# A change to a kernel

A Trainium2 kernel in Tile. Each change is traced through the code before it is run; then its result is given, and at the end why.

## The inputs

From the reference program:

~~~python
D_MODEL = 1024
BATCH = 1
SEQ = 256
DEPTH = 4
N_MIXERS = 3
HEAD_DIM = 64
ROT_DIM = HEAD_DIM // 4
ROPE_THETA = 500000.0
NORM_EPS = 1e-6
D_FF = 4 * D_MODEL
DIFF_HEADS = D_MODEL // (2 * HEAD_DIM)
DIFF_QK_WIDTH = DIFF_HEADS * 2 * HEAD_DIM
DIFF_V_DIM = 2 * HEAD_DIM
DIFF_IN = 2 * DIFF_QK_WIDTH + DIFF_HEADS * DIFF_V_DIM
DENSE_Q_BLOCK = 128
MOBA_HEADS = D_MODEL // HEAD_DIM
MOBA_BLOCK = 256
MOBA_TOPK = 3
MOBA_Q_CHUNK = 32
MOBA_IN = 3 * MOBA_HEADS * HEAD_DIM
SWA_HEADS = D_MODEL // HEAD_DIM
SWA_KV_HEADS = SWA_HEADS // 8
SWA_WINDOW = 128
SWA_Q_BLOCK = SWA_WINDOW
SWA_IN = (SWA_HEADS + 2 * SWA_KV_HEADS) * HEAD_DIM
N_DIFF = (DEPTH + 2) // 3
N_MOBA = (DEPTH + 1) // 3
N_SWA = DEPTH // 3
kernel_name = "hybrid_diff_moba_swa_sink_trunk"
_drawn_inputs = setup_inputs
def setup_inputs(seed: int = 0) -> dict:
    key = jax.random.key(seed)
    ks = jax.random.split(key, 24)
    f32 = jnp.float32
    nrm = lambda k, shape, scale: jax.random.normal(k, shape, f32) * scale
    x = jax.random.normal(ks[0], (BATCH, SEQ, D_MODEL), f32)
    positions = jnp.broadcast_to(jnp.arange(SEQ, dtype=jnp.int32)[None, :], (BATCH, SEQ))
    return {
        "x": x,
        "positions": positions,
        "attn_norm_g": 1.0 + nrm(ks[1], (DEPTH, D_MODEL), 0.02),
        "mlp_norm_g": 1.0 + nrm(ks[2], (DEPTH, D_MODEL), 0.02),
        "diff_w_in": nrm(ks[3], (N_DIFF, D_MODEL, DIFF_IN), D_MODEL ** -0.5),
        "diff_w_out": nrm(ks[4], (N_DIFF, DIFF_HEADS * DIFF_V_DIM, D_MODEL), (DIFF_HEADS * DIFF_V_DIM) ** -0.5),
        "diff_lam_q1": nrm(ks[5], (N_DIFF, HEAD_DIM), 0.1),
        "diff_lam_k1": nrm(ks[6], (N_DIFF, HEAD_DIM), 0.1),
        "diff_lam_q2": nrm(ks[7], (N_DIFF, HEAD_DIM), 0.1),
        "diff_lam_k2": nrm(ks[8], (N_DIFF, HEAD_DIM), 0.1),
        "diff_subln_g": 1.0 + nrm(ks[9], (N_DIFF, DIFF_V_DIM), 0.02),
        "moba_w_in": nrm(ks[10], (N_MOBA, D_MODEL, MOBA_IN), D_MODEL ** -0.5),
        "moba_w_out": nrm(ks[11], (N_MOBA, MOBA_HEADS * HEAD_DIM, D_MODEL), (MOBA_HEADS * HEAD_DIM) ** -0.5),
        "swa_w_in": nrm(ks[12], (N_SWA, D_MODEL, SWA_IN), D_MODEL ** -0.5),
        "swa_b_in": nrm(ks[13], (N_SWA, SWA_IN), 0.02),
        "swa_sinks": nrm(ks[14], (N_SWA, SWA_HEADS), 0.5),
        "swa_w_out": nrm(ks[15], (N_SWA, SWA_HEADS * HEAD_DIM, D_MODEL), (SWA_HEADS * HEAD_DIM) ** -0.5),
        "mlp_w_up": nrm(ks[16], (DEPTH, D_MODEL, D_FF), D_MODEL ** -0.5),
        "mlp_w_down": nrm(ks[17], (DEPTH, D_FF, D_MODEL), 0.5 * D_FF ** -0.5),
        "final_norm_g": 1.0 + nrm(ks[18], (D_MODEL,), 0.02),
    }
def setup_inputs(seed=0):
    import zlib
    import numpy as np
    out = dict(_drawn_inputs(seed))
    spreads = {}
    factors = {'mlp_norm_g': 3.19,
     'diff_subln_g': 3.591,
     'swa_b_in': 24.706,
     'swa_sinks': 20.581,
     'final_norm_g': 8.299}
    for name, (base, spread) in spreads.items():
        noise = np.random.default_rng([zlib.crc32(name.encode()), seed]).standard_normal(out[name].shape)
        drawn = base * np.exp(spread * noise) if base else spread * noise
        out[name] = __import__('jax').numpy.asarray(drawn.astype(out[name].dtype))
    for name, factor in factors.items():
        out[name] = (out[name] * factor).astype(out[name].dtype)
    return out
~~~

## The kernel

This version passes the check below. Parts that the changes do not touch are left out, as marked.

~~~python
import math
from contextlib import ExitStack
import numpy as np
import concourse.bass as bass
import concourse.tile as tile
from concourse import bass_isa, mybir
from concourse._compat import with_exitstack
from concourse.masks import make_identity
F32 = mybir.dt.float32
F32R = mybir.dt.float32r
I32 = mybir.dt.int32
AF = mybir.ActivationFunctionType
OP = mybir.AluOpType
AX = mybir.AxisListType
P = 128
D = 1024
S = 256
NT = S // P
DEPTH = 4
FF = 4096
HD = 64
# ... lines 22 to 25 left out
RAW = 4
SPLIT = 3
# ... lines 28 to 40 left out
def f(ap):
    return ap.bitcast(F32)
class Task:
    def __init__(self, engine, cost, do, after, lag, rank, take, order, name):
        self.lag, self.rank, self.order, self.name, self.ways = lag, rank, order, name, {engine: (cost, do)}
        self.after, self.take, self.gives, self.done = [x for x in after if x is not None], take or {}, [], 0.0
def after(x, engine):
    return x.lag if x.engine != engine else OWN if engine in ("DVE", "ACT") else 0.0
class Plan:
    def __init__(self, room):
        self.tasks, self.room, self.now, self.named = [], room, None, 0
    def add(self, engine, cost, do, after=(), lag=None, rank=1, take=None, named=True):
        lag = {"PE": 0.2, "POOL": 0.08}.get(engine, 0.13) if lag is None else lag
        t = Task(engine, cost, do, after, lag, rank, take, len(self.tasks), self.named if named else None)
        self.tasks.append(t)
        self.named += named
        return t
    def give(self, name, tasks, holder, i=0):
        back = [name, holder, i, len(tasks)]
        for t in tasks:
            t.gives.append(back)
    def forth(self, key):
        tokens = {k: [(0.0, x) for x in ids] for k, ids in self.room.items()}
        waits, ready, free, given = [len(t.after) for t in self.tasks], {}, {}, {}
        self.progress = 0.0
        def open_(t):
            t.from_ = {e: max([0.0] + [x.end + after(x, e) for x in t.after]) for e in t.ways}
            t.main = next(iter(t.ways))
            for engine in t.ways:
                ready.setdefault(engine, []).append(t)
# ... lines 71 to 117 left out
    def back(self, last):
        waits, ready, free, held = [len(t.before) for t in self.tasks], {}, {}, [0.0] * len(self.tasks)
# ... lines 120 to 151 left out
        last, found = self.forth(self.first_key), []
# ... lines 153 to 159 left out
        for self.now in sorted(self.tasks, key=lambda t: t.start):
            self.now.ways[self.now.engine][1]()
class Ordered:
    def __init__(self, tc, engine):
        self.tc, self.engine = tc, engine
# ... lines 165 to 170 left out
def trunk(ctx: ExitStack, tc: tile.TileContext, xT, gains, lams, swa_row, fng, weights, out):
    nc = tc.nc
    V, A, G, T = (Ordered(tc, x) for x in (nc.vector, nc.scalar, nc.gpsimd, nc.tensor))
    cst = ctx.enter_context(tc.tile_pool(name="cst", bufs=1))
    tiny = ctx.enter_context(tc.tile_pool(name="tiny", bufs=2))
    sb = ctx.enter_context(tc.tile_pool(name="sb", bufs=2))
    ps = ctx.enter_context(tc.tile_pool(name="ps", bufs=4, space=bass.MemoryType.PSUM))
    def bank(name, i=0):
        j = plan.now.got["wk"][i] if plan.now else 0
        return ps.tile([P, 512], F32, tag=f"wk{j}", name=name, bufs=1)
    def two_banks(name):
        return ps.tile([P, 2, 512], F32, tag="acc", name=name, bufs=2)
    def room(j, shape, name, dt=F32):
        return sb.tile(shape, dt, tag=f"slot{j}", name=name, bufs=1)
    def r3(n):
        return lambda t: t.rearrange("p (a b) -> p a b", a=n)
    plan = Plan({"wk": range(4), "acc": range(2), "raw": range(RAW), "w": range(SPLIT), "e": (4, 5),
                 "et": (6, 7, 12, 13), "q": (2, 3), "o": range(2), "ns": range(2), "sq": range(2)})
    add, give = plan.add, plan.give
    def act(n, do, after=(), more=0.0, **kw):
        return add("ACT", 0.105 + 0.00083 * n + more, do, after, **kw)
    def dve(n, do, after=(), more=0.0, **kw):
        return add("DVE", 0.072 + 0.00104 * n + more, do, after, **kw)
    PSUM, SCALED, SUMMED = -0.04, 0.09, 0.19
    def either(costs, to_act, to_dve, after=(), **kw):
# ... lines 196 to 199 left out
        A.activation(o, x, AF.Copy, scale=scale)
    def on_dve(o, x, scale):
        V.tensor_scalar(o, x, scale, None, op0=OP.mult)
    def pe(cost, do, after=(), rank=1, **kw):
        return add("PE", cost, do, after, rank=rank, **kw)
    main = [None, 0.0]
    def product(cost, do, after, take=None, named=True):
        main[0] = t = pe(cost, do, [*after, main[0]], 2, take=take, named=named)
        main[1] += cost
        t.done = main[1]
        return t
    def matmul(o, lhsT, rhs, start, stop):
        T.matmul(o, lhsT, rhs, start=start, stop=stop, skip_group_check=True)
    def transpose(o, x):
        T.transpose(o, x, ident)
    def mm3(o, lh, ll, rh, rl, start, stop):
        matmul(o, lh, rh, start, False)
# ... lines 217 to 245 stand in the diff
            s = slice(*self.cuts[h:h + 2])
            V.tensor_tensor(self.tiles["wlo"][:, s], self.tiles["raw"][:, s], f(self.tiles["whi"][:, s]), op=OP.subtract)
        def at(self, w, n, k):
            return r3(n)(self.tiles[("whi", "wlo")[w]])[:, k]
# ... lines 250 to 255 stand in the diff
        return pieces[-1]
    def release(x):
        give("w", [main[0]], x.hi[0])
    hT = [cst.tile([P, 512], F32, name=f"hT{j}") for j in range(4)]
    xv = xT.rearrange("(b p) t -> p b t", p=P)
    gn = cst.tile([P, 2 * DEPTH * 8 + 2 + NT], F32, name="gn")
    gv = gn[:, :2 * DEPTH * 8].rearrange("p (k l b) -> p k l b", k=2, l=DEPTH)
    sg = gn[:, 2 * DEPTH * 8:2 * DEPTH * 8 + 2]
    posi = gn[:, 2 * DEPTH * 8 + 2:].bitcast(I32)
    h_ready = [None] * 8
    def load_x(after):
        d = sum(x is not None for x in h_ready)
# ... lines 268 to 305 left out
    def rotary_tables():
        last = [add("GIVEN", 3.3, lambda: None, lag=0.0)]
        def tiny_op(do, more=0.05):
            last[:] = [dve(0, do, last, more, rank=4)]
        def small(do, more=0.0):
# ... lines 311 to 314 left out
        lo = cst.tile([P, NT, 8], F32, name="an_lo")
# ... lines 316 to 318 left out
        part = cst.tile([P, NT, 8], F32, name="turns_part")
        for turn, bits in ((2.0 ** 16 * math.pi, 10), (2.0 * math.pi, 9), (2.0 * math.pi, 20)):
            E, step = (G, small) if bits == 10 else (V, tiny_op)
            def less(x, c, E=E, step=step):
                if E is V:
                    step(lambda: V.scalar_tensor_tensor(x, q, -c, x, op0=OP.mult, op1=OP.add))
                else:
                    step(lambda: G.tensor_scalar(part, q, -c, None, op0=OP.mult))
                    step(lambda: G.tensor_tensor(x, x, part, op=OP.add))
# ... lines 328 to 344 left out
        tiny_op(lambda: V.scalar_tensor_tensor(ab, an, -1.0, an, op0=OP.mult, op1=OP.max))
        tiny_op(lambda: V.tensor_scalar(ab, ab, -1.0, math.pi / 2, op0=OP.mult, op1=OP.add))
        def sines():
            A.activation(sn, an, AF.Sin)
            A.activation(cc[:, :, 0:8], ab, AF.Sin)
        last[:] = [add("ACT", 1.6, sines, last, rank=4)]
        tiny_op(lambda: V.tensor_copy(cc[:, :, 8:16], cc[:, :, 0:8]))
        tiny_op(lambda: V.tensor_scalar(nsn, sn, -1.0, None, op0=OP.mult))
        return last[0]
    def lambdas(after):
        lam_init = [0.8 - 0.6 * math.exp(-0.3 * i) for i in (0, 3)]
        st = {}
        def load():
# ... lines 358 to 364 stand in the diff
        def last():
            V.tensor_tensor(nlam, st["ls"][:, 1], st["ls"][:, 0], op=OP.subtract)
            for s in range(2):
                V.tensor_scalar(nlam[:, s:s + 1], nlam[:, s:s + 1], -lam_init[s], None, op0=OP.add)
                V.tensor_scalar(sg[:, s:s + 1], sg[:, s:s + 1], 1.0 - lam_init[s], None, op0=OP.mult)
        a = add("DMA", 0.8, load, [after], lag=6.5)
        a = dve(512, first, [a], 0.2, rank=4)
        a = act(4, lambda: A.activation(st["ls"], st["ls"], AF.Exp), [a], 1.2, rank=4)
        return dve(0, last, [a], 0.4, rank=4)
    def rsqrt(y, x, n):
        t = tiny.tile([P, n], F32, tag="nw", name="nw", bufs=6)
        V.tensor_scalar(y.bitcast(I32), x.bitcast(I32), -0.5, 1597463007.0, op0=OP.mult, op1=OP.add)
        for _ in range(3):
            V.tensor_tensor(t, y, y, op=OP.mult)
# ... lines 379 to 381 left out
    class Normed:
        def __init__(self, gain):
            self.gain, self.both, self.acc = gain, [None] * 4, None
            self.x, self.r = (cst.tile([P, NT], F32, name=f"{x}{next(norms)}") for x in ("nx", "nr"))
            self.hi, self.lo, self.last = [None] * 8, [None] * 8, None
        def part(self, d, after, on_vector=False):
            j, b = d // 2, d % 2
            def high():
                if self.both[j] is None:
                    self.both[j] = sb.tile([P, 2, 2, S], F32R, tag=f"hg{j}", name=f"hg{j}", bufs=1)
                A.activation(self.both[j][:, b, 0], hT[j][:, S * b:S * b + S], AF.Copy, scale=self.gain[:, d:d + 1])
# ... lines 393 to 403 left out
        def sum(self, j, after, rank=1):
            st = {}
            def square():
                if j == 0:
                    self.acc = sb.tile([P, 512], F32, tag="acc2", name="acc2", bufs=1)
# ... lines 409 to 421 left out
        def row(self, rank=1):
            def do():
                self.s = sb.tile([P, S], F32, tag="rows", name="rows", bufs=1)
                G.partition_all_reduce(self.s, self.acc[:, :S], P, bass_isa.ReduceOp.add)
            held = add("DVE", 0.84, lambda: None, [self.last], lag=-0.84, rank=rank)
            return add("POOL", 1.95, do, [self.last, held], rank=rank)
        def column(self, rank=1):
            x = self.x
            def do():
                s = self.s.rearrange("p (t m) -> p t m", t=NT)
                V.tensor_tensor(s, s, ident[:, None, :].to_broadcast([P, NT, P]), op=OP.mult)
                V.tensor_reduce(x, s, axis=AX.X, op=OP.add)
                V.tensor_scalar(x, x, 1.0 / D, EPS, op0=OP.mult, op1=OP.add)
            return x, dve(512, do, [self.row(rank)], 0.48, rank=rank)
        def column_by_products(self):
            x = self.x
            st = {}
            def do():
                st["p"] = bank("p_sum")
                for t in range(NT):
                    matmul(st["p"][:, P * t:P * t + P], self.acc[:, P * t:P * t + P], ones, True, True)
            def done():
# ... lines 444 to 449 left out
        def factor(self, by_products):
# ... lines 451 to 454 left out
    PRODUCTS = ((0, 0), (1, 0), (0, 1))
    STEPS = (0.2267, 0.12)
    def proj(n, width):
        st, last = {}, []
# ... lines 459 to 465 left out
    def projected(n, w, st, ks, width=512, order=PRODUCTS):
        per, done = 2048 // width, []
        for at, (t, k, a, b) in enumerate((t, k, a, b) for k in ks for a, b in order for t in range(NT)):
            def do(t=t, k=k, a=a, b=b):
                if not st:
                    st["p"] = two_banks("p_in")
                matmul(st["p"][:, t, :width], n.both[k // 2][:, k % 2, a, P * t:P * t + P], w.at(b, per, k % per),
                       k + a + b == 0, k == 7 and (a, b) == order[-1])
# ... lines 474 to 476 left out
    def first_two(n):
        made, st, done, order = [], ({}, {}), ([], []), PRODUCTS[::2] + PRODUCTS[1:2]
        def load(y, h, parts, last):
            return add("DMA", 3.4 / parts, lambda: made[y].load(h, parts), last, lag=2.0, take={"raw": 1} if h == 0 else None)
        loads, last = [[] for _ in range(4)], []
# ... lines 482 to 487 left out
        for h in range(4):
            last = [load_x(last)]
            last = [load(2, h, 4, last)]
            loads[2] += last
        for h in range(2):
            last = [load(3, h, 2, last)]
            loads[3] += last
        for y in range(4):
            made.append(piece(parts=len(loads[y]), loads=loads[y], **{"cuts": (0, 512, 1024, 1536, 2048)} if y < 3 else {}))
        for k in range(4):
            for y in range(2):
                done[y].extend(projected(n, made[y], st[y], [k], order=order))
                if k == 3:
                    release(made[y])
        for y in range(2):
            done[y].extend(projected(n, made[2 + y], st[y], range(4, 8), order=order))
# ... lines 504 to 511 stand in the diff
        V.tensor_tensor(tb[:, :, :, 8:16], x[:, :, :, 0:8],
                        sn[:, :, None, :].to_broadcast([P, NT, nsub, 8]), op=OP.mult)
        V.tensor_tensor(x[:, :, :, 0:16], ta, tb, op=OP.add)
    def roped(x, nsub, after):
        return dve(96 * nsub, lambda: rope(x[0].rearrange("p t (s e) -> p t s e", e=HD), nsub), after, 0.34)
    COLS = (slice(1, 1 + P), slice(1 + P, 1 + 3 * P))
    def scores(q, k, both, mask, sinks, sums_of, after, begin=None):
        st = {}
        def products():
            st["p"] = [bank("p_s0"), bank("p_s1", 1)]
            (qh, ql), (kh, kl) = q(), k()
            for t, n in ((1, S), (0, P)):
                o = st["p"][t][:, :2 * n].rearrange("p (h m) -> p h m", h=2)
                a = slice(P * t, P * t + P)
# ... lines 526 to 531 left out
        first = pe(0.85 if both else 1.07, products, after, take={"wk": 2, "e": 1})
# ... lines 533 to 561 left out
        st = {}
        def do():
            st["p"] = bank("p_t")
            for j in range(3):
                transpose(st["p"][:, P * j:P * j + P], e()[:, 1 + P * j:1 + P * j + P])
# ... lines 567 to 571 left out
    class Keys:
        def __init__(self, both, after):
# ... lines 574 to 587 left out
        st = {}
        def do():
            st["p"] = bank("p_qk")
            for b in range(n):
                for t in range(NT):
                    transpose(st["p"][:, S * b + P * t:S * b + P * t + P], src(b, t))
        a = pe(0.225 * n, do, after, take={"wk": 1})
        return (lambda: st["p"][:, :S * n].rearrange("p (b m) -> p b m", m=S)), a
    class Queries:
        def __init__(self, both, src, after):
            p, a = turn(src, 2, after)
            def high():
                j = plan.now.got["q"][0]
                self.high = sb.tile([P, 2, S], F32R, tag=f"u{j - 2}", name="qh", bufs=1)
                self.both = room(j, [P, 2, 2, S], "qhl", F32R)
                A.activation(self.high, p(), AF.Copy, scale=0.125)
# ... lines 604 to 619 left out
        def high():
            for h, s in enumerate(HALVES):
                A.activation(keys.tiles[0][s, :n, h, :], p()[s], AF.Copy)
# ... lines 623 to 629 left out
        hi = add("ACT", 0.36 + 0.0017 * S * n, high, [a])
        lo = dve(2 * S * n, low, [hi], 0.3)
# ... lines 632 to 634 left out
        def __init__(self, slot):
            self.slot, self.parts, self.l0, self.et, self.ready, self.turn = slot, [None] * 8, {}, {}, {}, {}
# ... lines 637 to 673 left out
                ss = st["ss"] = tiny.tile([P, 2 * NT], F32, tag="ss", name="ss")
# ... lines 675 to 681 left out
                V.scalar_tensor_tensor(st["ss"], st["ss"], 1.0 / P, el, op0=OP.mult, op1=OP.add)
# ... lines 683 to 694 left out
            def high():
                st["both"] = room(14 + g, [P, 2, 2, S], "oo", F32R)
                A.activation(st["both"][:, :, 0], r3(2)(st["q"]), AF.Copy, scale=gain)
            def low():
                V.scalar_tensor_tensor(st["both"][:, :, 1], r3(2)(st["q"]), gain, f(st["both"][:, :, 0]),
                                       op0=OP.mult, op1=OP.subtract)
# ... lines 701 to 716 left out
        def __init__(self, mask, sinks):
            self.parts, self.mask, self.sinks, self.et, self.ready, self.turn = [None] * 8, mask, sinks, {}, {}, {}
# ... lines 719 to 761 left out
            def high():
                st["both"] = room(14 + g, [P, 2, 2, S], "oo", F32R)
                A.activation(st["both"][:, :, 0], r3(2)(st["p"]), AF.Copy)
            def low():
                V.tensor_tensor(st["both"][:, :, 1], r3(2)(st["p"]), f(st["both"][:, :, 0]), op=OP.subtract)
# ... lines 767 to 784 left out
        for at, c in enumerate((0, 1, "v", 2, 3, "v")):
# ... lines 786 to 822 left out
    def windowed(n, r, keys):
        st = {}
        def load():
# ... lines 826 to 829 left out
        loaded = add("DMA", 2.0, load, [main[0]], lag=2.0)
        negated = dve(0, lambda: V.tensor_scalar(st["rest"][:, 272:288], st["rest"][:, 256:272], -1.0, None, op0=OP.mult),
                      [loaded])
        class Sinks:
            def __init__(self, b):
                self.b = b
# ... lines 836 to 839 left out
        for c, (width, other, pairs) in enumerate(((512, S, (0,)), (256, 0, (1,)), (512, 0, (2, 3)))):
            p, last, begin = proj(n, width)
            got, tile = [], [lambda: room(0, [P, NT, 512], "vkq"), lambda: sb.tile([P, NT, S], F32, tag="o", name="qn"),
# ... lines 843 to 870 left out
    def joined(o, p, after):
        st = {}
        def cross():
            st["c"] = r3(2)(sb.tile([P, 512], F32, tag="cross", name="cross"))
            A.activation(st["c"], p()[..., S:], AF.Copy)
        a = act(512, cross, after, PSUM, rank=-1)
        return dve(512, lambda: V.tensor_tensor(o(), p()[..., :S], st["c"], op=OP.add), [a], 0.1, rank=-1)
    def out_proj(parts, n):
        banks, adds, begins = {}, [], []
        for g in range(4):
# ... lines 881 to 884 left out
            for a, d in order:
                def do(a=a, d=d, w=w, g=g):
                    if d // 4 not in banks:
                        banks[d // 4] = two_banks(f"p_d{d // 4}")
                    c, x = slice(P * d, P * d + P), parts[2 * g + a][2]
                    mm3(banks[d // 4][:, d // 2 % 2, S * (d % 2):S * (d % 2) + S], w.at(0, 2, a)[:, c], w.at(1, 2, a)[:, c],
                        x(0), x(1), g + a + d % 2 == 0, g + a == 4)
                t = product(0.36, do, [*parts[2 * g + a][:2], w.ready(0, 2, a), w.ready(1, 2, a)],
                            {"acc": 1} if g + a == 0 and d % 4 == 0 else None)
                if g + a == 0 and d % 4 == 0:
                    begins.append(t)
                if g == 3 and a and d % 4 == 3:
                    for j in (d // 2 - 1, d // 2):
                        s = dve(512, lambda j=j: V.tensor_tensor(hT[j], banks[j // 2][:, j % 2], hT[j], op=OP.add), [t],
                                rank=3)
                        adds.append(s)
                        n.part(2 * j, [s])
                        n.part(2 * j + 1, [s])
# ... lines 903 to 910 stand in the diff
            turn = (0, 1) if g % 2 == 0 else (1, 0)
            order = [(b, part, k) for part in turn for b in range(2) for k in range(8)]
            if g == 0:
                order = [(b, part, 4 * q + k) for q in range(2) for part in turn for k in range(4) for b in range(2)]
            for at, (b, part, k) in enumerate(order):
                def do(b=b, part=part, k=k, w=w, st=st, turn=turn):
                    if not st:
# ... lines 918 to 930 stand in the diff
                V.scalar_tensor_tensor(st["u"], st["t"], 0.0, st["t"], op0=OP.max, op1=OP.mult)
            def high(st=st, g=g):
                st["both"] = room(g, [P, 2, 2, S], "uu", F32R)
# ... lines 934 to 944 stand in the diff
            st = {}
            def to():
                st["y"] = sb.tile([P, 512], F32, tag="y", name="y")
                return r3(2)(st["y"])
            def scaled():
                V.tensor_tensor(r3(2)(st["y"]), r3(2)(st["y"]), row[0][:, None, :].to_broadcast([P, 2, S]), op=OP.mult)
                V.tensor_tensor(hT[j], st["y"], hT[j], op=OP.add)
            a = joined(to, p, [last])
            s = dve(1024, scaled, [a, row[1]], 0.2)
            n.part(2 * j, [s])
            n.part(2 * j + 1, [s])
            n.sum(j, [s])
            give("acc", [a], begin)
        for d in range(8):
            if d % 2 == 0:
                st = {}
            for h in range(2):
                w = piece()
                for part, k in ((part, k) for part in ((0, 1), (1, 0))[h] for k in range(16)):
                    def do(d=d, h=h, k=k, part=part, w=w, st=st):
                        if not st:
                            st["p"] = two_banks("p_down")
                        block_step(st["p"][:, d % 2], w.at(part, 16, k), us[16 * h + k][1](), part,
                                   h + k + part == 0, h == 1 and part == 0 and k == 15)
                    at = d % 2 + h + k + part
                    t = product(STEPS[part], do, [us[16 * h + k][0], w.ready(part, 16, k)], {"acc": 1} if at == 0 else None)
                    begin = t if at == 0 else begin
# ... lines 972 to 974 left out
    def stream_by_tokens():
        res, squares, last = [], [], None
        ends = main[0]
        def turns(x):
            if x == 0:
                res.extend(room(16 + t, [P, D], f"res{t}") for t in range(NT))
            squares.append(sb.tile([P, 2, 512], F32, tag=f"hg{2 + x}", name="squares", bufs=1))
            for j in range(2):
                V.transpose(squares[x][:, j], hT[2 * x + j])
        def moved(x, a):
            of = squares[x][32 * a:32 * a + 32].rearrange("p j (b t q k) -> p t q (j b) k", b=2, t=NT, q=4)
            for t in range(NT):
                for q in range(4):
                    to = res[t][32 * q:32 * q + 32, 512 * x:512 * x + 512].rearrange("p (c a k) -> p a c k", c=4, a=4)
                    A.activation(to[:, a], of[:, t, q], AF.Copy)
# ... lines 990 to 998 stand in the diff
        x = cst.tile([P, NT], F32, name="fx")
        r = cst.tile([P, NT], F32, name="fr")
        last = []
        def load():
            last.extend(sb.tile([P, D], F32, tag=f"hg{t}", name=f"last{t}", bufs=1) for t in range(NT))
            st["grow"] = sb.tile([P, D], F32, tag="hg2", name="grow", bufs=1)
            nc.sync.dma_start(st["grow"], bcast(fng, D))
        loaded = add("DMA", 1.0, load, [factor[1], res[1]], lag=2.0)
        squares, gained, ends_of = {0: [], 1: []}, {0: [], 1: []}, {}
# ... lines 1008 to 1014 stand in the diff
                             accum_out=ss[:, t, part:part + 1])
            a = dve(hi - lo, scaled, [*after, res[1], loaded], 0.15)
            ends_of[t] = [a]
            if hi - lo > S or lo % 512 == 0:
                squares[t].append(act(hi - lo, square, [a], SUMMED))
            else:
                plan.named += 1
            gained[t].append(dve(hi - lo, lambda: V.tensor_tensor(
                last[t][:, lo:hi], res[0][t][:, lo:hi], st["grow"][:, lo:hi], op=OP.mult), [a]))
            return a
        def gathered(t, p, after):
            def do():
                y = res[0][t][:, 512:]
                V.scalar_tensor_tensor(y, p(), factor[0][:, t:t + 1], y, op0=OP.mult, op1=OP.add)
            return dve(512, do, [after, res[1]], 0.15, named=False)
        def send(t):
            o = slice(t, t + 1)
            rows = slice(P * t, P * t + P)
# ... lines 1033 to 1043 left out
            def left():
                A.activation(last[t][:, :384], last[t][:, :384], AF.Copy, scale=r[:, o])
                A.dma_start(out[rows, :384], last[t][:, :384])
            def right():
                V.tensor_scalar(last[t][:, 384:], last[t][:, 384:], r[:, o], None, op0=OP.mult)
                nc.sync.dma_start(out[rows, 384:], last[t][:, 384:])
            a = dve(0, mean, squares[t][:2], 0.05)
            if t:
                a = dve(256, rest, [a, *ends_of[t]], 0.15, named=False)
            a = add("POOL", 0.55, power, [a])
            if t:
                act(384, left, [a, *gained[t]], SCALED)
                dve(320, right, [a, *gained[t]], SCALED)
# ... lines 1057 to 1095 stand in the diff
    row = cst.tile([P, S], F32, name="row")
    n = Normed(gv[:, 0, 0, :])
    for i in range(DEPTH):
        parts = mixer_layer(i, n)
        if i == 0:
            plan.named = 617
        n = Normed(gv[:, 1, i, :])
        adds = out_proj(parts, n)
        held = {}
        def then(g):
# ... lines 1106 to 1108 left out
            if g == 2 and i + 1 < DEPTH:
                s = n.row()
                def do(n=n):
                    V.tensor_scalar(row, n.s, 1.0 / D, EPS, op0=OP.mult, op1=OP.add)
                    V.reciprocal(row, row)
                held["row"] = (row, dve(1700, do, [s], 0.15))
            elif g == 2:
                factor = cst.tile([P, NT], F32, name="factor")
                other = cst.tile([P, 1], F32, name="other")
                x, a = n.column()
                held["factor"] = (factor, dve(0, lambda: V.reciprocal(factor, x), [a]))
                add("POOL", 0.6, lambda: G.tensor_tensor(other, factor[:, :1], minus_half[:, :1], op=OP.pow),
# ... lines 1121 to 1132 stand in the diff
def swa_columns(a):
    q, k, v = by_pairs(a[..., :1024]), a[..., 1024:1152], a[..., 1152:]
    return np.concatenate([v, k, q[..., :256]], axis=-1), q[..., 256:512], q[..., 512:]
def weight_pieces(arr):
    out = []
    def rows(w):
        out.append(w.reshape(-1, P, w.shape[1]).transpose(1, 0, 2).reshape(P, 2048))
    for i in range(DEPTH):
# ... lines 1141 to 1148 left out
        else:
            q, k, v = (wi[:, 1024 * j:1024 * j + 1024] for j in range(3))
            qk = [np.concatenate([x[:, 256 * c:256 * c + 256] for x in (q, k)], axis=1) for c in range(4)]
# ... lines 1152 to 1154 left out
            for w, h in order:
                rows(w[512 * h:512 * h + 512])
        for g in range(4):
            rows(wo[256 * g:256 * g + 256])
        up, down = arr("mlp_w_up")[i], arr("mlp_w_down")[i]
        for g in range(16):
            rows(up[:, 256 * g:256 * g + 256])
        if i + 1 < DEPTH:
            for d in range(8):
# ... lines 1164 to 1172 stand in the diff
    from concourse.bass_utils import run_bass_kernel_spmd
    def arr(name):
        return np.asarray(inputs[name])
    def blocks(g):
        return np.ascontiguousarray(np.moveaxis(g.reshape(*g.shape[:-1], 8, P), -1, 0))
    given = {
        "xT": arr("x")[0].T,
        "gains": np.concatenate(
            [blocks(arr("attn_norm_g")).reshape(P, -1), blocks(arr("mlp_norm_g")).reshape(P, -1),
             arr("diff_subln_g").T, arr("positions")[0].reshape(NT, P).T.view(np.float32)], axis=1),
        "lams": np.stack([arr("diff_lam_" + x) for x in ("q1", "k1", "q2", "k2")]),
        "swa_row": np.concatenate(
# ... lines 1185 to 1190 left out
    for name, a in given.items():
        a = np.ascontiguousarray(a)
        arrays[f"in_{name}"] = a
        args.append(nc.dram_tensor(f"in_{name}", a.shape, mybir.dt.from_np(a.dtype), kind="ExternalInput").ap())
    args.append(nc.dram_tensor("out", (S, D), F32, kind="ExternalOutput").ap())
    with tile.TileContext(nc) as tc:
        trunk(tc, *args)
    res = run_bass_kernel_spmd(nc, [arrays], core_ids=[0])
    return np.asarray(res.results[0]["out"])[None]
~~~

## The check

Each version is built for the chip and then run in the instruction-level simulator with its race detector on. The run must end, and the outputs must be finite and agree with the reference within bounds. A version can fail by a data race, a semaphore race, a deadlock, NaN or inf, wrong values, a read of memory that it has not written, or a refusal by the build. The simulator fills memory that was never written with NaN and refuses most reads of bytes that still belong to an earlier tile. Tile gives a tile its slot at its first write; tiles of one tag take their slots in the order in which the code first writes them, while other ready work may be reordered; a deadlock over slots is found when the kernel is built. The race detector takes semaphore waits and drains, with what follows from them, as order. Queue order serves between TensorE's matmuls and transposes, except in the row-tile case below; on another engine it does not order a compute instruction's write after an earlier compute instruction's read, whatever the distance. It also counts as data races, when nothing orders them, two engines on one PSUM bank and 32-partition quadrant, reads included; two matmuls from different row tiles of one tiling mode into one bank and quadrant; and two Pool instructions in which different Q7 cores both read or both write the same 16 partitions, the cores being counted from each operand's start partition. A wait on an engine's compute instruction covers its earlier compute instructions. Most reads of SBUF or PSUM bytes last written under another tensor's name are refused, padding included.

## Change 1, to the kernel above

~~~diff
--- before.py
+++ after.py
@@ -217,29 +217,36 @@
         matmul(o, lh, rl, False, False)
         matmul(o, ll, rh, False, stop)
     class Piece:
-        def __init__(self, i, parts=1, loads=None, cuts=(0, 1024, 2048)):
+        def __init__(self, i, parts=1, loads=None, cuts=(0, 1024, 2048), split=True):
             self.i, self.hi, self.lo = i, [], []
             self.cuts, self.tiles = cuts, {}
             load = loads or []
             for h in range(len(load), parts):
                 load.append(add("DMA", 3.2 / parts, lambda h=h: self.load(h, parts), load[-1:], lag=2.0,
                                 take={"raw": 1} if h == 0 else None, named=h == 0))
-            for h, (lo, hi) in enumerate(zip(cuts, cuts[1:])):
-                got = load[(hi - 1) * parts // 2048]
-                a = act(hi - lo, lambda h=h: self.high(h), [got, *self.hi[-1:]], take={"w": 1} if h == 0 else None, rank=3)
+            self.got = [load[(hi - 1) * parts // 2048] for hi in cuts[1:]]
+            self.loaded = load[0]
+            if split:
+                self.split(self.got)
+                give("raw", self.lo[-1:], load[0])
+        def split(self, got):
+            self.hi, self.lo = [], []
+            for h, (lo, hi) in enumerate(zip(self.cuts, self.cuts[1:])):
+                a = act(hi - lo, lambda h=h: self.high(h), [got[h], *self.hi[-1:]], take={"w": 1} if h == 0 else None, rank=3)
                 b = dve(hi - lo, lambda h=h: self.low(h), [a], rank=3)
                 self.hi.append(a)
                 self.lo.append(b)
-            give("raw", self.lo[-1:], load[0])
         def load(self, h, parts):
             if h == 0:
-                self.tiles["raw"] = sb.tile([P, 2048], F32, tag="raw", name=f"raw{self.i}", bufs=RAW)
+                j = plan.now.got["raw"][0]
+                self.tiles["raw"] = sb.tile([P, 2048], F32, tag=f"raw{j}", name=f"raw{self.i}", bufs=1)
             s = slice(2048 * h // parts, 2048 * (h + 1) // parts)
             nc.sync.dma_start(self.tiles["raw"][:, s], weights[self.i, :, s])
         def high(self, h):
             if h == 0:
+                j = plan.now.got["w"][0]
                 for t in ("whi", "wlo"):
-                    self.tiles[t] = sb.tile([P, 2048], F32R, tag=t, name=f"{t}{self.i}", bufs=SPLIT)
+                    self.tiles[t] = sb.tile([P, 2048], F32R, tag=f"{t}{j}", name=f"{t}{self.i}", bufs=1)
             s = slice(*self.cuts[h:h + 2])
             A.activation(self.tiles["whi"][:, s], self.tiles["raw"][:, s], AF.Copy)
         def low(self, h):
@@ -250,6 +257,18 @@
         def ready(self, w, n, k):
             last = (k + 1) * 2048 // n
             return (self.hi, self.lo)[w][sum(c < last for c in self.cuts[1:])]
+    class Form(Piece):
+        def __init__(self, of, got, number):
+            self.i, self.cuts, self.tiles, self.of = number, of.cuts, {}, of
+            self.split(got)
+        def high(self, h):
+            self.tiles["raw"] = self.of.tiles["raw"]
+            super().high(h)
+    def less(o, x, y, after):
+        def do(h):
+            s = slice(1024 * h, 1024 * h + 1024)
+            V.tensor_tensor(o.tiles["raw"][:, s], x.tiles["raw"][:, s], y.tiles["raw"][:, s], op=OP.subtract)
+        return [dve(1024, lambda h=h: do(h), [x[h] for x in after], rank=3, named=False) for h in range(2)]
     pieces = []
     def piece(**kw):
         pieces.append(Piece(len(pieces), **kw))
@@ -358,7 +377,7 @@
             st["lv"] = sb.tile([P, 4, 2, HD], F32, tag="y", name="lv")
             nc.sync.dma_start(st["lv"], bcast(lams, 8 * HD))
         def first():
-            lp = st["lp"] = sb.tile([P, 2, 2, HD], F32, tag="ropea", name="lp")
+            lp = st["lp"] = sb.tile([P, 2, 2, HD], F32, tag="ropea", name="lp", bufs=1)
             st["ls"] = cst.tile([P, 2, 2], F32, name="ls")
             V.tensor_tensor(lp, st["lv"][:, 0::2], st["lv"][:, 1::2], op=OP.mult)
             V.tensor_reduce(st["ls"], lp, axis=AX.X, op=OP.add)
@@ -504,8 +523,8 @@
             release(made[2 + y])
         return [(lambda t, y=y: st[y]["p"][:, t], done[y][-NT:], done[y][0]) for y in range(2)]
     def rope(x, nsub):
-        ta = sb.tile([P, NT, nsub, 16], F32, tag="ropea", name="ropea")
-        tb = sb.tile([P, NT, nsub, 16], F32, tag="ropeb", name="ropeb")
+        ta = sb.tile([P, NT, nsub, 16], F32, tag="ropea", name="ropea", bufs=1)
+        tb = sb.tile([P, NT, nsub, 16], F32, tag="ropeb", name="ropeb", bufs=1)
         V.tensor_tensor(ta, x[:, :, :, 0:16], cc[:, :, None, :].to_broadcast([P, NT, nsub, 16]), op=OP.mult)
         V.tensor_tensor(tb[:, :, :, 0:8], x[:, :, :, 8:16],
                         nsn[:, :, None, :].to_broadcast([P, NT, nsub, 8]), op=OP.mult)
@@ -903,8 +922,42 @@
                     give("acc", adds[-2:], begins[d // 4])
             release(w)
         return adds
-    def up_proj(n, then):
-        us = []
+    class Sums:
+        def __init__(self, g, first, second):
+            self.ready, self.tiles = {}, {}
+            (a, x), (b, y) = first, second
+            tags = (("y", 2), ("y", 2), ("ropea", 1)) if g == 1 else (("o", 2), ("o", 2), ("ropeb", 1))
+            def half(of, i):
+                return r3(2)(of["u"])[:, :, P * i:P * i + P]
+            def open_():
+                both = room(g - 1, [P, 2, 2, 2, P], "uu", F32R)
+                self.tiles.update({"a": both[:, 0], 1: both[:, 1]})
+            def high_a():
+                open_()
+                A.activation(self.tiles["a"][:, 0], half(x, 0), AF.Copy)
+            def low_a():
+                V.tensor_tensor(self.tiles["a"][:, 1], half(x, 0), f(self.tiles["a"][:, 0]), op=OP.subtract)
+            hi = act(256, high_a, [a], named=False)
+            self.ready["a"] = dve(256, low_a, [hi], named=False)
+            def raw(i):
+                return f(self.tiles[i][:, 1])
+            def sums():
+                for i, (tag, bufs) in enumerate(tags):
+                    self.tiles[2 + i] = sb.tile([P, 2, 2, P], F32R, tag=tag, name="ss", bufs=bufs)
+                V.tensor_tensor(self.tiles[1][:, 1], half(x, 1), half(y, 1), op=OP.add)
+                V.tensor_tensor(self.tiles[2][:, 1], raw(1), half(x, 0), op=OP.subtract)
+            def others():
+                V.tensor_tensor(self.tiles[3][:, 1], half(x, 0), half(x, 1), op=OP.subtract)
+                V.tensor_tensor(self.tiles[4][:, 1], half(y, 0), raw(2), op=OP.subtract)
+            s = dve(512, sums, [a, b, hi], 0.15, named=False)
+            s = dve(512, others, [s], 0.15, named=False)
+            self.used = [s, self.ready["a"]]
+            for i in range(1, 5):
+                hi = act(256, lambda i=i: A.activation(self.tiles[i][:, 0], raw(i), AF.Copy), [s], named=False)
+                self.ready[i] = dve(256, lambda i=i: V.tensor_tensor(
+                    self.tiles[i][:, 1], raw(i), f(self.tiles[i][:, 0]), op=OP.subtract), [hi], named=False)
+    def up_proj(n, then, forms=None):
+        us, pair, read, done, used = [], {}, [None, None], [], {}
         for g in range(16):
             w = piece()
             st = {}
@@ -918,13 +971,15 @@
                         st["p"] = two_banks("p_up")
                     block_step(st["p"][:, b], w.at(part, 8, k)[:, P * b:P * b + P], n.both[k // 2][:, k % 2], part,
                                k == 0 and part == turn[0], k == 7 and part == turn[1])
-                t = product(STEPS[part], do, [n.lo[k], w.ready(part, 8, k)], {"acc": 1} if at == 0 else None)
+                held = [read[-2]] if forms is not None and at == 0 else []
+                t = product(STEPS[part], do, [n.lo[k], w.ready(part, 8, k), *held], {"acc": 1} if at == 0 else None)
                 begin = t if at == 0 else begin
             release(w)
             def sum_to(st=st):
                 st["t"] = sb.tile([P, 512], F32, tag="relu", name="relu")
                 return r3(2)(st["t"])
-            a = joined(sum_to, lambda st=st: st["p"], [t])
+            a = joined(sum_to, lambda st=st: st["p"], [t, *(done[-2:-1] if forms is not None else [])])
+            read.append(a)
             give("acc", [a], begin)
             def squared(st=st, g=g):
                 st["u"] = sb.tile([P, 512], F32, tag=f"u{g % 2}", name="u", bufs=1)
@@ -934,11 +989,25 @@
                 A.activation(st["both"][:, :, 0], r3(2)(st["u"]), AF.Copy)
             def low(st=st):
                 V.tensor_tensor(st["both"][:, :, 1], r3(2)(st["u"]), f(st["both"][:, :, 0]), op=OP.subtract)
-            a = dve(512, squared, [a])
+            done.append(dve(512, squared, [a, *(used[g - 2] if forms is not None and g > 1 else [])]))
+            a = done[-1]
+            if forms is not None and g < 4:
+                if g % 2:
+                    forms.append(Sums(g, pair, (a, st)))
+                pair = (a, st)
+                if g % 2 == 0:
+                    then(g)
+                    us += [None, None]
+                    continue
             a = act(512, high, [a])
             a = dve(512, low, [a])
+            used[g] = [a]
+            if forms and g in (1, 3):
+                used[g] = used[g - 1] = [a, *forms[-1].used]
             us += [(a, lambda st=st, b=b: st["both"][:, b]) for b in range(2)]
             then(g)
+        if forms is not None:
+            forms.append(read)
         return us
     def down_proj(us, n, row):
         def into(j, p, last, begin):
@@ -990,9 +1059,9 @@
         for x in range(2):
             z = dve(1024, lambda x=x: turns(x), [ends, last], 0.1, named=False)
             for a in range(4):
-                last = add("ACT", 1.7, lambda x=x, a=a: moved(x, a), [z], named=False)
+                last = add("ACT", 1.7, lambda x=x, a=a: moved(x, a), [z, last], named=False)
         return res, last
-    def down_out(us, factor):
+    def down_out(us, factor, forms):
         st = {}
         res = stream_by_tokens()
         ss = cst.tile([P, NT, 4], F32, name="fss")
@@ -1008,7 +1077,7 @@
         def ended(t, p, lo, hi, part, after):
             def scaled():
                 y = res[0][t][:, lo:hi]
-                V.scalar_tensor_tensor(y, p(), factor[0][:, t:t + 1], y, op0=OP.mult, op1=OP.add)
+                V.scalar_tensor_tensor(y, p()[:, lo % 512:lo % 512 + hi - lo], factor[0][:, t:t + 1], y, op0=OP.mult, op1=OP.add)
             def square():
                 sq = sb.tile([P, 512], F32, tag="sq", name="sq")
                 A.activation(sq[:, :hi - lo], res[0][t][:, lo:hi], AF.Square, scale=1.0 / math.sqrt(D),
@@ -1057,39 +1126,138 @@
             else:
                 act(D, whole, [a, *gained[t]], SCALED)
                 plan.named += 1
+        b11, b12 = piece(split=False), piece(split=False)
+        early = [piece()]
+        b22 = piece(split=False)
+        early.append(piece())
+        b21 = piece(split=False)
+        early += [piece(), piece()]
+        got11, got12, got22, got21 = (x.got for x in (b11, b12, b22, b21))
+        part, read = {}, forms[-1]
+        part[1] = Form(b11, got11, 1)
+        t1 = less(b11, b12, b11, [got12, part[1].lo])
+        part[5] = Form(b11, t1, 5)
+        t3 = less(b12, b22, b12, [got22, t1])
+        t2 = less(b11, b22, b11, [got22, part[5].lo])
+        part[6] = Form(b11, t2, 6)
+        part[7] = Form(b12, t3, 7)
+        part[3] = Form(b22, got22, 3)
+        t4 = less(b11, b21, b11, [got21, part[6].lo])
+        part[4] = Form(b11, t4, 4)
+        part[2] = Form(b21, got21, 2)
+        give("raw", [part[4].lo[1]], b11.loaded)
+        give("raw", [part[7].lo[1]], b12.loaded)
+        give("raw", [part[3].lo[1], t2[1], t3[1]], b22.loaded)
+        give("raw", [part[2].lo[1], t4[1]], b21.loaded)
+        left = {1: "a", 2: (0,), 3: 4, 4: (1,), 5: 1, 6: 2, 7: 3}
+        sums, at, begin, began, z = {}, {}, {}, set(), None
+        def bank_of(x):
+            if x not in sums:
+                if x in (1, 5, 3, 8):
+                    sums[x] = bank(f"p_{x}")
+                else:
+                    both = two_banks("p_last")
+                    sums.update({y: both[:, j] for j, y in enumerate((6, 7) if x in (6, 7) else (2, 4))})
+            return sums[x]
+        def taken(x):
+            if x in begin:
+                return None
+            for y in ((x,) if x in (1, 5, 3, 8) else (6, 7) if x in (6, 7) else (2, 4)):
+                begin[y] = None
+            return {"wk": 1} if x in (1, 5, 3, 8) else {"acc": 1}
+        def start(x):
+            new = x not in began
+            began.add(x)
+            return new
+        def strassen(i):
+            nonlocal z
+            w = part[i]
+            for k in range(4):
+                g, b = k // 2, k % 2
+                form, new = left[i], start(i)
+                def do(k=k, g=g, b=b, form=form, new=new):
+                    if isinstance(form, tuple):
+                        u, s = us[4 * g + 2 + b][1](), slice(P * form[0], P * form[0] + P)
+                        hi, lo = u[:, 0, s], u[:, 1, s]
+                    else:
+                        x = forms[g].tiles[form]
+                        hi, lo = x[:, 0, b], x[:, 1, b]
+                    mm3(bank_of(i), hi, lo, w.at(0, 4, k), w.at(1, 4, k), new, False)
+                need = us[4 * g + 2 + b][0] if isinstance(form, tuple) else forms[g].ready[form]
+                take = taken(i)
+                z = product(0.68, do, [need, w.ready(1, 4, k), *(read[-1:] if i == 6 else [])], take, named=False)
+                if take:
+                    begin[i] = z
+                at[i] = z
+            release(w)
+        def plain(w, c, q, last):
+            nonlocal z
+            ends = []
+            steps = [(t, k, 0, 512) for k in range(4) for t in range(NT)]
+            if c and last:
+                steps = [(0, k, 0, 512) for k in range(4)] + [(1, k, x, x + S) for x in (0, S) for k in range(4)]
+            for t, k, lo, hi in steps:
+                apart, x = c and last and t, ((2, 4), (3, 8))[c][t]
+                new = k == 0 if apart else start(x)
+                def do(t=t, k=k, lo=lo, hi=hi, apart=apart, new=new, x=x):
+                    if apart and lo + k == 0:
+                        sums.update({(1, x): bank("p_end", x // S) for x in (0, S)})
+                    u, s = us[4 * q + k][1](), slice(P * t, P * t + P)
+                    mm3((sums[1, lo] if apart else bank_of(x))[:, lo:hi], u[:, 0, s], u[:, 1, s],
+                        w.at(0, 4, k)[:, lo:hi], w.at(1, 4, k)[:, lo:hi], new, last and k == 3)
+                take = {"wk": 2} if apart and lo + k == 0 else None if apart else taken(x)
+                z = product(0.68 if hi - lo > S else 0.36, do, [us[4 * q + k][0], w.ready(1, 4, k), *(read[-2:-1] if take and x == 2 else [])],
+                            take, named=lo == 0)
+                if take and not apart:
+                    begin[x] = z
+                if last and k == 3:
+                    ends.append((t, lo, hi, z))
+            release(w)
+            return ends
+        def shared():
+            x = {}
+            def first():
+                for y, tag in enumerate(("cross", "cross", "relu")):
+                    x[y] = sb.tile([P, 512], F32, tag=tag, name="common")
+                A.activation(x[0], sums[1], AF.Copy)
+            def into(t, c, y):
+                o = res[0][t][:, 512 * c:512 * c + 512]
+                return lambda: V.scalar_tensor_tensor(o, x[y], factor[0][:, t:t + 1], o, op0=OP.mult, op1=OP.add)
+            def add_to(y, p, z):
+                return lambda: V.tensor_tensor(x[y], sums[p], x[z], op=OP.add)
+            a = act(512, first, [at[1], res[1]], PSUM, named=False)
+            give("wk", [a], begin[1])
+            ready = [dve(512, lambda: into(0, 0, 0)(), [a, factor[1]], named=False)]
+            a = dve(512, add_to(0, 6, 0), [*ready, at[6]], named=False)
+            b = dve(512, add_to(1, 5, 0), [a, at[5]], named=False)
+            ready.append(dve(512, lambda: into(0, 1, 1)(), [b], named=False))
+            a = c = dve(512, add_to(0, 7, 0), [b, at[7]], named=False)
+            ready.append(dve(512, lambda: into(1, 0, 0)(), [a], named=False))
+            a = dve(512, add_to(2, 5, 0), [a], named=False)
+            give("wk", [a], begin[5])
+            ready.append(dve(512, lambda: into(1, 1, 2)(), [a], named=False))
+            return ready
+        strassen(1)
+        strassen(5)
+        plain(early[0], 0, 2, False)
+        strassen(6)
+        strassen(7)
+        plain(early[1], 0, 3, False)
+        strassen(3)
+        strassen(4)
+        plain(early[2], 0, 4, False)
+        strassen(2)
+        ready = shared()
+        plain(early[3], 0, 5, False)
         for c in range(2):
-            banks, ends = {}, []
-            for q in range(8):
-                w = piece()
-                steps = [(t, k) for k in range(4) for t in range(NT)]
-                steps = [(t, k, 0, 512) for t, k in steps]
-                if q == 7 and c:
-                    steps = [(0, k, 0, 512) for k in range(4)] + [(1, k, x, x + S) for x in (0, S) for k in range(4)]
-                for at, (t, k, lo, hi) in enumerate(steps):
-                    apart = c and q == 7 and t
-                    def do(t=t, k=k, w=w, q=q, c=c, banks=banks, lo=lo, hi=hi, apart=apart):
-                        if apart and lo + k == 0:
-                            banks.update({(1, x): bank("p_end", x // S) for x in (0, S)})
-                        if not banks:
-                            if c:
-                                banks.update({x: bank("p_last", x) for x in range(NT)})
-                            else:
-                                both = two_banks("p_last")
-                                banks.update({x: both[:, x] for x in range(NT)})
-                        u, s = us[4 * q + k][1](), slice(P * t, P * t + P)
-                        mm3(banks[(1, lo) if apart else t][:, lo:hi], u[:, 0, s], u[:, 1, s], w.at(0, 4, k)[:, lo:hi], w.at(1, 4, k)[:, lo:hi],
-                            (k if apart else q + k) == 0, q + k == 10)
-                    z = product(0.68 if hi - lo > S else 0.36, do, [us[4 * q + k][0], w.ready(1, 4, k)],
-                                {("wk" if c else "acc"): 2 if c else 1} if q + at == 0 else
-                                {"wk": 2} if apart and lo + k == 0 else None, named=lo == 0)
-                    if c and q == 6 and t and k == 3:
-                        before_end = gathered(t, lambda banks=banks: banks[1], z)
-                    if q == 7 and k == 3:
-                        ends.append((t, lo, hi, z))
-                release(w)
-            for t, lo, hi, z in ends:
-                ended(t, lambda t=t, lo=lo, hi=hi, banks=banks: banks[(1, lo) if (1, lo) in banks and t else t][:, lo:hi],
-                      512 * c + lo, 512 * c + hi, c + (lo > 0), [ends[-1][-1]] if c == 0 else [z, before_end] if t else [z])
+            for q in range(6 - 4 * c, 8):
+                ends = plain(piece(), c, q, q == 7)
+                if c and q == 6:
+                    before_end = gathered(1, lambda: sums[8], z)
+            for t, lo, hi, end in ends:
+                ended(t, lambda t=t, lo=lo, hi=hi, c=c: sums[1, lo] if c and t else sums[((2, 4), (3, 8))[c][t]],
+                      512 * c + lo, 512 * c + hi, c + (lo > 0),
+                      [*ready, *([ends[-1][-1]] if c == 0 else [end, before_end] if t else [end])])
                 if c and hi == 512:
                     send(t)
     made = {}
@@ -1121,12 +1289,13 @@
                     [held["factor"][1]])
             elif g == 3 and i + 1 == DEPTH:
                 plan.named += 8
-        us = up_proj(n, then)
+        forms = [] if i + 1 == DEPTH else None
+        us = up_proj(n, then, forms)
         if i + 1 < DEPTH:
             n = Normed(gv[:, 0, i + 1, :])
             down_proj(us, n, held["row"])
         else:
-            down_out(us, held["factor"])
+            down_out(us, held["factor"], forms)
     plan.run()
 def by_pairs(a):
     return np.moveaxis(a.reshape(*a.shape[:-1], 2, 8, HD), -3, -2).reshape(a.shape)
@@ -1164,9 +1333,10 @@
                 for h in range(2):
                     rows(down[2048 * h:2048 * h + 2048, P * d:P * d + P])
         else:
-            for c in range(2):
-                for q in range(8):
-                    rows(down[512 * q:512 * q + 512, 512 * c:512 * c + 512])
+            a, b = (np.concatenate([down[x:x + 256], down[x + 512:x + 768]]) for x in (0, 256))
+            at = [down[512 * q:512 * q + 512, 512 * c:512 * c + 512] for c in range(2) for q in range(2, 8)]
+            for w in (a[:, :512], a[:, 512:], at[0], b[:, 512:], at[1], b[:, :512], *at[2:]):
+                rows(w)
     return out
 def kernel(**inputs):
     import concourse.bacc as bacc
~~~

### Trace

1. Hunks in order.
- `Piece`: `split` becomes a method; tags `raw{j}`, `whi{j}`, `wlo{j}` (bufs=1) come from plan tokens; same bytes as 4 and 3 slots.
- `Form`, `less`: re-split another piece's raw tile; in-place VectorE subtract on raw.
- `lp`, `ta`, `tb`: `ropea`/`ropeb` go to bufs=1.
- `Sums`: F32R tiles in `slot0`/`slot2` and tags `y`, `o`, `ropea`, `ropeb`.
- `up_proj`: last layer only; g=0,2 skip `high`/`low`; new plan edges.
- `moved`: chained on `last`.
- `ended`: column slice moves inside `scaled`.
- `down_out`: Strassen products in `wk` and `acc` banks, `shared()`, one `acc` give fewer than takes.
- `weight_pieces`: new order of the last 16 pieces.

2. Does the host order match the `piece()` calls? Host: a[:, :512], a[:, 512:], at[0], b[:, 512:], at[1], b[:, :512], at[2:]. Calls: b11, b12, early0, b22, early1, b21, early2, early3, then c=0 q=6,7 and c=1 q=2..7. at[0..5] are c=0 q=2..7, at[6..11] c=1. early0..3 are used with q=2,3,4,5. The count is 6+10=16, the same as before.

3. Do the K rows match? `a` holds rows 0-255 and 512-767, i.e. g=0 and g=2; `b` holds g=1 and g=3. In `strassen`, k=0..3 gives (g,b)=(0,0),(0,1),(1,0),(1,1); `forms[0]` is built from g=0,1 and `forms[1]` from g=2,3. `us[4*g+2+b]` gives 2,3,6,7, which are the g=1 and g=3 blocks. The `None` entries 0,1,4,5 are never read, as `plain` starts at `us[8]`.

4. Is the algebra right? With A11=half(x,0), A21=half(x,1), A12=half(y,0), A22=half(y,1): S1=A21+A22, S2=S1−A11, S3=A11−A21, S4=A12−S2. Weights: T1=B12−B11, T2=B22−T1, T3=B22−B12, t4=B21−T2=−T4. Products: P1=A11B11, P2=A12B21, P3=S4B22, P4=A22(−T4), P5=S1T1, P6=S2T2, P7=S3T3. `shared`: C11 gets P1 (bank 2 holds P2); x0=P1+P6; C12 gets x0+P5 (bank 3 holds P3); x0+=P7 goes to C21 (bank 4 holds −A22T4); C22 gets x0+P5. This is Winograd's form. `plain` maps (c,t) to banks 2,4,3,8 accordingly.

5. Start flags. Order: `strassen(1)` starts 1, `strassen(5)` starts 5, `plain(early[0])` starts 2 (t=0,k=0) and 4 (t=1,k=0), then 6, 7, 3. `strassen(4)` and `strassen(2)` find `start` false and add on. Each is a whole 512-column bank with one start. Bank 8 starts at c=1, q=2. The `p_end` pair starts at k==0 in separate banks. Products are chained through `main[0]`, so emission follows this order.

6. PSUM tokens. `wk` 1, 5, 3 are taken, and `shared` gives back 1 and 5. Bank 8 takes one; `{"wk": 2}` then finds two of four free. `acc`: (2,4) and (6,7) take both slots and nothing later needs one. `read[-2:-1]` and `read[-1:]` place those takes after the g=14 and g=15 `joined`. No cycle appears here.

7. `ended` slices. c=0: lo=0, `p()[:, 0:512]`. c=1, t=1, lo=768, hi=1024: `768 % 512 = 256`, so columns 256:512 of `sums[1, 256]`, the columns `plain` wrote. Both ranges agree.

8. In-place raw updates. t1 overwrites b11 half h after `part[1].lo[h]`; t3 overwrites b12 after t1 read it; t2 follows `part[5].lo`; t4 follows `part[6].lo`. Each dependency list puts the reader first in emission, and Tile draws its waits from that order. Raw tokens: b11 and b12 hold two, early0 takes and returns one, b22 holds a third, early1 cycles through the fourth, b21 takes it; early2 waits for `part[7].lo[1]`, which needs only `w` tokens freed by products 1, 5 and early0, all ahead of it in the chain. The plan's chooser (lines 71-117) is left out.

9. g=1 holds both `y` slots and `ropea`; g=3 holds both `o` slots and `ropeb`, each until the Strassen product that reads its tile. `y` is used otherwise by `lv` and `down_proj`, both earlier. Each tile is 2·2·128·4 = 2048 B, equal to `y` and `o`. `ropea` at bufs=1 sized to 2048 B grows at most a little. `u0`/`u1` reuse at g+2 is ordered by `used[g-2]`, which includes `others` and `low_a`. The SBUF total cannot be formed.

10. Who writes each `Sums` byte before its read? `sums` writes tile1[:,1] and tile2[:,1]; `others` writes tile3 and tile4[:,1], reading `raw(2)` after `sums`. `hi` writes [:,0] from `raw(i)`; the final VectorE op rewrites [:,1] in place over exactly the same elements. `open_` runs in `high_a`, which `sums` follows through `hi`. No byte is read before it is written.

11. What do those intermediate writes hold? `V.tensor_tensor(self.tiles[1][:, 1], half(x, 1), half(y, 1), op=OP.add)` writes S1 through an F32R operand, since `both` is `room(..., F32R)` and no `f()` wraps the output. The same holds for S2, S3, S4. The kernel's split idiom depends on this write rounding: `A.activation(whi, raw, AF.Copy)` followed by `wlo = raw - f(whi)` gives a nonzero low part only if the F32R write drops bits, and three matmuls per product are spent on it. The Trainium skill's "DMA: Bandwidth & Descriptors" states that a float32r destination always casts, in line with that. The width of float32r: the Trainium skill does not say.

12. Following it. S1 is stored rounded. `raw(1)` reads the rounded value; `hi` copies it to [:,0] unchanged, as it is already representable; lo = raw − hi = 0. S2 = round(round(S1) − A11), S4 inherits that error and is rounded again. So P3, P5, P6, P7 use single-width left operands with no low part. The errors do not cancel: C21 = P1+P6+P7−A22T4 carries δS2·T2 + δS3·T3, C12 carries δS1, δS2, δS4 terms with weight sums larger than one entry. This touches 1024 of the 4096 K rows of the last down projection, directly before the final norm with gain about 8.3. The values stay finite. Whether the error passes the bound depends on the tolerance, which is not printed; every other product in the kernel keeps its low part, which points to a tight one.

13. Remaining operands. `add_to` has one PSUM input (`sums[p]`) and one SBUF input. `cross` is taken twice at bufs=2, `relu` once. x[1] and x[2] are first written by their own `add_to`. `into` follows `res[1]`, now the end of a chain over all `moved` tasks. ScalarE reads bank 1 after `at[1]`; banks 6 and 7 share one tile, with waits drawn by Tile.

14. Weighing. Order, indices, algebra, start flags and slots close on printed lines. The one open fault is step 12, present on every schedule if F32R writes round: lost low parts of S1-S4, giving finite values off the reference. Less likely are a build refusal over space or the reused tags, or an error small enough to pass. The forecast is wrong values.

Verdict before the run: it gives wrong values (chance of passing: 38 in 100).

### Result

The version passed the check.

## Why change 1 passed

A near version read memory that it had not written, or went out of bounds:

~~~text
RuntimeError: Attempt to read data for sbuf tensor res0_10342 (id: 1383) accessed memory that's potentially conflicting with
  - oo_9068 (line 184, id: 1220)
~~~

From that version to this one:

~~~diff
--- before.py
+++ after.py
@@ -1060,5 +1060,5 @@
             z = dve(1024, lambda x=x: turns(x), [ends, last], 0.1, named=False)
             for a in range(4):
-                last = add("ACT", 1.7, lambda x=x, a=a: moved(x, a), [z], named=False)
+                last = add("ACT", 1.7, lambda x=x, a=a: moved(x, a), [z, last], named=False)
         return res, last
     def down_out(us, factor, forms):
~~~

The weakest place is the early read of `res`. `res0` takes `room(16 + t, ...)`, the slot that `room(14 + g, ..., "oo", F32R)` held for g=2. Eight `moved(x, a)` tasks fill it, each writing only `to[:, a]`, yet every reader waits on the single task `res[1]`.

The rule comes from the code: `sorted(self.tasks, key=lambda t: t.start)` emits tasks by planned start, and Tile draws its waits from that order. Here a reader of `res0` emitted ahead of its writer gets the earlier tile's bytes, which the simulator refuses.

With `[z]`, `res[1]` is only `moved(1, 3)`, and `turns(1)` follows only `moved(0, 3)`; six tasks have no edge to any reader. One was likely emitted late, so `res0_10342` was read where `oo_9068` still lay. The message does not name the reader; it is likely an `into` of `shared()`. With `[z, last]` all eight form one chain, so `res[1]` covers every column.

`[z]` also stands in the earlier passing kernel. There the readers were `ended` and `gathered`, behind the q=7 and q=6 products, likely late enough by schedule alone. This change adds earlier readers and more ScalarE work.

The `Sums` writes through F32R remain in this version and stayed within bounds in the simulator; on the chip, not run.

The trace in hindsight. Step 14's forecast went wrong; it rested on step 12, which took an unproved rounding as fact. Step 12 states "S1 is stored rounded" and "lo = raw − hi = 0", assuming that a VectorE write through an F32R operand rounds. The cited DMA page covers casts during DMA only, not engine writes. Step 11 admitted the width was unknown and step 12 that the tolerance was unprinted, so step 14 rested its forecast on two unknowns. The "gain about 8.3" scales the reference equally and does not enlarge relative error. Step 12's "The errors do not cancel" is too broad even if the writes round: S2 and S4 are built from the stored S1, so an error δ in S1 enters C12 as δ(T1 + T2 − B22), which is zero because T2 = B22 − T1. The run does not show whether no rounding occurred or the error was small.

Step 13 gave the real risk one sentence, "`into` follows `res[1]`, now the end of a chain over all `moved` tasks", which is true, but it did not note that `slot16` held `oo` or that each of the eight tasks fills only a part of `res`, so that the chain is what keeps the read safe.

Step 1's "one `acc` give fewer than takes" is false: `down_out` takes `acc` twice and gives none back.

To carry over. When a change adds an earlier reader of a tile that several planned tasks fill in parts, check that the one task it waits on follows all the writers, since emission order sets Tile's waits. A wrong-values forecast that rests on lost low parts needs a stated rounding rule for that engine and a size against the bound.
